# A change to a kernel

A Trainium2 kernel in raw Bass. Each change is traced through the code before it is run; then its result is given, and at the end why.

## The inputs

From the reference program:

~~~python
D_MODEL = 2048
BATCH = 1
SEQ = 256
DEPTH = 1
D_HGRN = D_MODEL // 2
HGRN_HEAD_DIM = 128
HGRN_HEADS = D_HGRN // HGRN_HEAD_DIM
D_CONV = D_MODEL - D_HGRN
D_MIX = D_HGRN + D_CONV
CONV_WIDTH = 3
CHUNK = 64
D_FF = -(-8 * D_MODEL // (3 * 256)) * 256
EPS = 1e-6
SPLIT_SIZES = (D_HGRN, D_HGRN, D_HGRN, D_HGRN, D_HGRN, D_CONV, D_CONV, D_CONV)
D_IN_PROJ = sum(SPLIT_SIZES)
SPLIT_OFFSETS = [int(o) for o in np.cumsum(SPLIT_SIZES)[:-1]]
N_HEADS_MLA = 8
Q_LORA_RANK = 512
KV_LORA_RANK = 512
QK_NOPE_DIM = 128
QK_ROPE_DIM = 64
QK_HEAD_DIM = QK_NOPE_DIM + QK_ROPE_DIM
V_HEAD_DIM = 128
MLA_WIDTH = N_HEADS_MLA * V_HEAD_DIM
N_HEADS_SB = 8
SB_HEAD_DIM = 128
SB_WIDTH = N_HEADS_SB * SB_HEAD_DIM
D_FF_2 = -(-8 * D_MODEL // (3 * 256)) * 256
D_IN = Q_LORA_RANK + KV_LORA_RANK + QK_ROPE_DIM + 3 * SB_WIDTH + 2 * D_MODEL
Q_BLOCK = 128
ROPE_THETA = 10000.0
_drawn_inputs = setup_inputs
def setup_inputs(seed=0):
    out = dict(first_inputs(seed))
    for name, value in second_inputs(seed + 1).items():
        if name != "x":
            out[name + "_2"] = value
    return out
def setup_inputs(seed=0):
    import zlib
    import numpy as np
    out = dict(_drawn_inputs(seed))
    spreads = {}
    factors = {'hgrn_norm_w': 6.934,
     'ffn_norm_w': 4.356,
     'final_norm_w': 2.677,
     'g_norm1_2': 7.138,
     'g_norm2_2': 4.209,
     'g_q_latent_2': 8.0,
     'g_kv_latent_2': 8.0,
     'g_q_head_2': 8.0,
     'g_k_head_2': 8.0}
    for name, (base, spread) in spreads.items():
        noise = np.random.default_rng([zlib.crc32(name.encode()), seed]).standard_normal(out[name].shape)
        drawn = base * np.exp(spread * noise) if base else spread * noise
        out[name] = __import__('jax').numpy.asarray(drawn.astype(out[name].dtype))
    for name, factor in factors.items():
        out[name] = (out[name] * factor).astype(out[name].dtype)
    return out
~~~

## The kernel

This version passes the check below. Parts that the changes do not touch are left out, as marked.

~~~python
from contextlib import ExitStack
import numpy as np
import concourse.bass as bass
from concourse import mybir
F32 = mybir.dt.float32
F32R = mybir.dt.float32r
U8 = mybir.dt.uint8
ALU = mybir.AluOpType
ACT = mybir.ActivationFunctionType
AX_X = mybir.AxisListType.X
ds = bass.ds
P = 128
S = 256
TT = S // P
D = 2048
KT = D // P
NB = 512
CK = 2
# ... lines 19 to 21 left out
DH = 1024
HEADS = DH // P
FF = 5632
FKT = FF // P
GH_HEADS = 2
GROUPS = HEADS // GH_HEADS
GW = GH_HEADS * P
LEVELS = 7
NOPE, ROPE, VD = 128, 64, 128
QH = NOPE + ROPE
LAT = 512
C_PE, C_SB, C_GA = 2 * LAT, 2 * LAT + ROPE, 2 * LAT + ROPE + 3 * DH
# ... lines 34 to 58 stand in the diff
        (r > t).astype(np.float32),
        np.ones((P, P), np.float32),
        before, np.ones((P, P), np.float32), before,
        (r % 32 == t % 32).astype(np.float32),
    ], 1)
    causal = np.where(t <= r, 0.0, -1e30)
# ... lines 65 to 71 stand in the diff
class Count:
    def __init__(self, eng, sem):
        self.eng, self.sem, self.n, self.shift = eng, sem, 0, 0
    def done(self, ins):
        ins.then_inc(self.sem, 1)
        self.n += 1
        self.eng.wait_ge(self.sem, self.n + self.shift)
# ... lines 79 to 83 left out
def build_program(nc, a, out):
    V, A, T = nc.vector, nc.scalar, nc.tensor
    with ExitStack() as ctx:
        def sb(name, shape, dt=F32, stack=ctx):
            return stack.enter_context(nc.sbuf_tensor(name, shape, dt))
        def sem(name):
            return ctx.enter_context(nc.semaphore(name))
        ada = sb("ada", [P, ADA * 4])
        raw = sb("raw", [P, RING, CK, NB])
        hi = sb("hi", [P, RING, CK, NB], F32R)
        lo = sb("lo", [P, RING, CK, NB], F32R)
# ... lines 95 to 109 stand in the diff
            m_gk = sb("m_gk", [P, ROPE], stack=use)
        ada_acc = sb("ada_acc", [P, NB])
        bada = sb("bada", [P, ADA * 4])
        cact = sb("cact", [P, KT])
        small = sb("small", [P, 6, 32])
        mod = sb("mod", [P, KT])
        ident = plain[:, 0:P]
        after = plain[:, P:2 * P]
# ... lines 118 to 148 left out
        with ExitStack() as use:
            xn = sb("xn", [P, TT, D], stack=use)
            stage = sb("stage", [P, 2, CK, S], stack=use)
            with ExitStack() as inner:
                wrow = sb("wrow", [P, D], stack=inner)
            with ExitStack() as inner:
                ada_ring3 = sb("ada_ring3", [P, ADA_RING, CK, NB], stack=inner)
# ... lines 156 to 170 stand in the diff
            h_c = sb("h_c", [P, 4 * P], stack=use)
            h_o = sb("h_o", [P, 4 * P], stack=use)
            h_sq = sb("h_sq", [P, 4 * P], stack=use)
        with ExitStack() as use:
# ... lines 175 to 183 left out
        with ExitStack() as use:
# ... lines 185 to 213 left out
            y_b = sb("y_b", [P, HEADS, S], stack=use)
        with ExitStack() as use:
            acc = use.enter_context(nc.psum_tensor("acc", [P, 2, TT, NB], F32))
            tp = use.enter_context(nc.psum_tensor("tp", [P, 2, NB], F32))
# ... lines 218 to 224 stand in the diff
        s_piece = [sem(f"x_piece{j}") for j in range(4)]
        s_ident, s_gain = sem("ident_loaded"), sem("gain_loaded")
        raw_ready = [sem(f"raw_ready{k}") for k in range(RING)]
        hi_ready, lo_ready = sem("hi_ready"), sem("lo_ready")
        chunk_used = sem("chunk_used")
        acc_free = [sem("acc_free0"), sem("acc_free1")]
        ada_ready = [sem(f"ada_ready{k}") for k in range(ADA_RING)]
        ada_used, ada_summed, ada_col, ada_kept = sem("ada_used"), sem("ada_summed"), sem("ada_col"), sem("ada_kept")
# ... lines 233 to 245 left out
        CH, BL = {}, {}
# ... lines 247 to 258 left out
        def sp_chunk(sp, c, i, per, src, n=NB):
            if c >= RING or later(i):
                sp.wait_ge(lo_ready, i * per + c - RING + 1)
# ... lines 262 to 273 left out
        def pe_chunk(pe, c, i, per, into, kt, first, last, n=NB, left=(op_hi, op_lo), half=None):
# ... lines 275 to 294 left out
        def sp_pairs(sp, name, n, src, also=None):
# ... lines 296 to 415 left out
        def dve_operand(dve, cd, g0, n, kt0, only=None):
# ... lines 417 to 510 left out
        def dve_ada_at(dve, cd, n, ring, before=True):
# ... lines 512 to 517 left out
        def pe_ada_at(pe, n, before=True):
# ... lines 519 to 521 left out
        s_tr, s_cols, s_cact = sem("setup_transposed"), sem("setup_columns"), sem("setup_c")
        s_table = sem("tables_loaded")
# ... lines 524 to 560 left out
                row += 1
            pool.dma_start(rows[0:96, 1], a["b_ada_2"][0].rearrange("(m p) -> m p", p=P)).then_inc(s_const, 16)
# ... lines 563 to 569 stand in the diff
            T.transpose(aux[:, 0, 0:16], rows[0:16, 0], ident[0:16, 0:16]).then_inc(s_tr, 1)
        def pe_columns(pe):
            pe.wait_ge(s_const, 11 * 16)
            T.transpose(aux[:, 1, 0:C_END], rows[0:C_END, 0], ident[0:C_END, 0:C_END])
            T.transpose(aux[:, 0, P:P + 96], rows[0:96, 1], ident[0:96, 0:96]).then_inc(s_tr, 1)
        def act_start(act):
            act.dma_start(ident, a["k_plain"][:, 0:P]).then_inc(s_ident, 16)
# ... lines 577 to 579 left out
        def act_columns(act):
            act.wait_ge(s_tr, 2)
            A.activation(cact[:], aux[:, 1, C_C:C_C + KT], ACT.Silu).then_inc(s_cact, 1)
        def dve_start(dve):
            V.memset(small[:, 4, 0:1], 0.0).then_inc(s_zero, 1)
            dve.wait_ge(s_tr, 1)
            V.tensor_copy(cols[:, 0:16], aux[:, 0, 0:16]).then_inc(s_cols, 1)
        def dve_columns(dve):
# ... lines 588 to 599 stand in the diff
            return ins
        def act_in1_readout(act, b):
# ... lines 602 to 604 left out
            act_scaled(act, IN1[b][0], acc[:, b % 2], IN1[b][1]).then_inc(acc_free[b % 2], 1)
        def act_in1(act):
            for c in range(32):
                if c == 0:
                    act_chunk(act, CH["in1"], 0, 32)
                    act.wait_ge(s_cols, 1)
# ... lines 611 to 632 left out
        def dve_in1(dve, cd):
            for c in range(32):
# ... lines 635 to 645 left out
                if c == 12:
                    norm_end(dve, cd, 0)
# ... lines 648 to 655 stand in the diff
                    dve_ada(dve, cd, A_IN1, 0, ADA_AT[c - 16], ada_ring0)
                if c == 27:
# ... lines 658 to 664 stand in the diff
                    pe.wait_ge(s_first, 16)
                elif g % 2 == 0 or g == 1:
# ... lines 667 to 670 left out
            for b in range(4):
                if b >= 2:
                    pe.wait_ge(acc_free[b % 2], 1)
                for k in range(8):
                    if b == 0:
                        if 0 < k < 7:
                            operand(k + 1)
                        pe.wait_ge(op_ready, OG["h1"] + k + 1)
# ... lines 679 to 692 stand in the diff
        def sp_rec(sp):
            for g in range(GROUPS):
# ... lines 695 to 699 left out
        def act_rec_gates(act, g):
# ... lines 701 to 709 stand in the diff
            act.wait_ge(h_sem["abs"], g + 1)
            A.activation(h_g[:], h_g[:], ACT.Exp, scale=-1.0).then_inc(h_sem["exp"], 1)
            act.wait_ge(h_sem["exp"], g + 1)
            A.activation(h_g[:], h_g[:], ACT.Ln, bias=1.0).then_inc(h_sem["ln"], 1)
        def act_rec_keys(act, g):
            act.wait_ge(h_sem["k"], g * 2 + 1)
            A.activation(h_k[:], h_k[:], ACT.Exp, scale=-1.0).then_inc(h_sem["k"], 1)
        def act_rec_readout(act, n):
# ... lines 718 to 738 stand in the diff
                    act_chunk(act, rec_chunk(g, k), 0, 4 * RC)
                    if k == 1:
                        if g:
                            act_rec_readout(act, 3 * g - 1)
                        else:
# ... lines 744 to 751 stand in the diff
                        if k == 16:
# ... lines 753 to 761 left out
        def dve_rec_keys(dve, cd, g):
            if g == 0:
                dve.wait_ge(acc_free[0], 2)
            if g == 2:
                dve.wait_ge(h_sem["blk"], 4)
            cd.done(V.tensor_copy(h_q[:], PR(0, g)))
            dve.wait_ge(h_sem["ln"], g + 1)
            for t in range(TT):
                ins = V.scalar_tensor_tensor(out=h_k[:, t], in0=zz(g)[:, t], scalar=0.0, in1=h_g[:, t], op0=ALU.max, op1=ALU.add)
                if t == 0:
                    cd.done(ins)
# ... lines 773 to 797 stand in the diff
                cd.done(V.copy_predicated(h_a[:].rearrange("p (x n) -> p x n", x=4), mk, aux[:, s % 2].rearrange("p (x n) -> p x n", x=4)))
# ... lines 799 to 821 stand in the diff
            sq = h_sq[:].rearrange("p (x n) -> p x n", x=4)
            cd.done(V.tensor_tensor(sq, o_heads, o_heads, ALU.mult))
            cd.done(V.tensor_reduce(ss, sq, AX_X, ALU.add))
            cd.done(V.tensor_scalar(v, ss, 1.0 / P, EPS, ALU.mult, ALU.add))
            V.reciprocal(r, v).then_inc(h_sem["var"], 1)
        def dve_rec_y(dve, cd, g):
            v, y, tmp = (small[:, j, 0:4] for j in (1, 3, 4))
            dve.wait_ge(h_sem["root"], g + 1)
            cd.done(V.tensor_tensor(tmp, y, y, ALU.mult))
            cd.done(V.tensor_tensor(tmp, tmp, v, ALU.mult))
            cd.done(V.tensor_scalar(tmp, tmp, -0.5, 1.5, ALU.mult, ALU.add))
            cd.done(V.tensor_tensor(y, y, tmp, ALU.mult))
            cd.done(V.tensor_tensor(o_heads, o_heads, y.unsqueeze(2).to_broadcast([P, 4, P]), ALU.mult))
# ... lines 835 to 842 stand in the diff
                    dve_chunk(dve, rec_chunk(g, k), 0, 4 * RC)
# ... lines 844 to 848 left out
                    if k == 3:
# ... lines 850 to 865 stand in the diff
                        if k == 17:
# ... lines 867 to 926 stand in the diff
                    ins = T.matmul(aux[:, s % 2, x4 * P:(x4 + 1) * P], kd[:, x4 * P:(x4 + 1) * P],
# ... lines 928 to 934 stand in the diff
                    pe.wait_ge(h_sem["blk"], 5)
                if g == GROUPS - 1:
# ... lines 937 to 946 left out
            for g in range(GROUPS):
                last = g == GROUPS - 1
                pe.wait_ge(h_sem["k"], g * 2 + 2)
                if g:
                    pe.wait_ge(h_sem["copied"], g)
                transposed(g, 0)
                transposed(g, 1)
                for k in range(RC):
                    if k == 0:
                        if g:
                            pe.wait_ge(h_sem["blk"], 3 * g - 1)
                        else:
                            pe.wait_ge(acc_free[0], 2)
# ... lines 960 to 982 stand in the diff
                            pe_conv(pe, 1)
# ... lines 984 to 987 left out
        cv = {n: sem("conv_" + n) for n in ("u", "tr", "evac", "y", "zero")}
# ... lines 989 to 991 left out
        def conv_bank(m):
            return (tp if m < CV_HALF else aux)[:, m % 2]
        def pe_conv(pe, m):
# ... lines 995 to 1001 stand in the diff
            for j, src in enumerate((cc, cb)):
                for t in range(TT):
                    ins = T.transpose(conv_bank(m)[:, (2 * j + t) * P:(2 * j + t + 1) * P], src[:, t, m * P:(m + 1) * P], ident)
            ins.then_inc(cv["tr"], 1)
        def act_conv(act, m):
            if m == 0:
                act.wait_ge(cv["zero"], 1)
            act.wait_ge(cv["tr"], m + 1)
# ... lines 1010 to 1014 left out
        def dve_conv_input(dve, half):
            dve.wait_ge(h_sem["blk"], 9 if half == 0 else 11)
            c = slice(half * NB, (half + 1) * NB)
            V.tensor_tensor(cc[:, :, c], cc[:, :, c], ch[:, :, c], ALU.mult).then_inc(cv["u"], 1)
        def dve_conv(dve, cd, m):
# ... lines 1020 to 1027 left out
            V.tensor_tensor(l, y, h.bitcast(F32), ALU.subtract).then_inc(cv["y"], 1)
        WK = (4, 5, 0, 1, 2, 3, 6, 7)
        LEFT = (((op2_hi, op2_lo), 0), ((op2_hi, op2_lo), 2)) + tuple(((op_hi, op_lo), kt) for kt in (0, 2, 4, 6, 12, 14))
        def sp_out1(sp):
            for c in range(32):
                b, k = c // 8, c % 8
# ... lines 1034 to 1040 stand in the diff
            for c in range(32):
                if c == 3:
                    act_rec_readout(act, 3 * GROUPS - 1)
# ... lines 1044 to 1080 left out
        def pe_out1(pe, ahead):
# ... lines 1082 to 1084 left out
            for c in range(32):
# ... lines 1086 to 1088 left out
                        pe.wait_ge(h_sem["blk"], 3 * GROUPS - 1 + b)
# ... lines 1090 to 1098 left out
                left, kt = LEFT[k]
                pe_chunk(pe, CH["out1"] + c, 0, 32, acc[:, b % 2], kt, k == 0, k == 7, left=left)
                if c == 0:
                    pe.wait_ge(h_sem["copied"], GROUPS)
# ... lines 1103 to 1202 left out
        def dve_product(dve, n, i, roots=None):
# ... lines 1204 to 1207 left out
            if later(i):
                dve.wait_ge(f["tr"], i)
# ... lines 1210 to 1217 left out
            dve.sem_inc(acc_free[p1])
        def dve_turn(dve, n, i):
            V.transpose(f_g[:].rearrange("p t n -> p (t n)"), f_a[:].rearrange("p t n -> p (t n)")).then_inc(ff[n]["tr"], 1)
        def dve_gu(dve, cd, n, feed, roots=None, begun=None):
# ... lines 1222 to 1224 left out
            def pair(i, with_ada):
                if with_ada and not isinstance(i, int):
                    cd.enter(i, 1, 9)
                for m in range(2):
                    for k in range(8):
# ... lines 1230 to 1237 left out
                        if roots and not later(i) and m == 1 and k == 3:
                            norm_end(dve, cd, roots)
                            for t in range(TT):
                                dve.sem_inc(norm_ready)
# ... lines 1242 to 1244 left out
                            dve_turn(dve, n, i - 1)
                        if with_ada:
# ... lines 1247 to 1252 stand in the diff
        def pe_gu(pe, n, feed):
            name = f"gu{n}"
            def at(with_ada):
                def f(i, k):
                    if with_ada:
# ... lines 1258 to 1263 stand in the diff
                pe_ada(pe, A_DN1 - 1, 0)
        STEPS = 44
        DN1_ADA = 5 * 8
# ... lines 1267 to 1276 stand in the diff
        def sp_dn(sp, n, w):
            for j in range(STEPS):
# ... lines 1279 to 1307 left out
        def dve_dn(dve, cd, n, lo_done, readout, roots=None):
            f, c0 = ff[n], CH[f"dn{n}"]
            for j in range(STEPS):
                q, kc = dn_at(j)
                dve.wait_ge(f["sp"], j + 1)
                V.tensor_tensor(f_lo[:, j % 2], hid[:, 2 * kc:2 * kc + 2, :], f_hi[:, j % 2].bitcast(F32), ALU.subtract).then_inc(lo_done, 1)
# ... lines 1314 to 1430 left out
        C2 = CH["in2"]
        G_UP, G_SB, G_GATE, G_PP, G_OUT, G_END = (CH[n] - C2 for n in ("up", "in2b", "in2c", "pp", "out2", "gu2"))
# ... lines 1433 to 1503 left out
        yb_split = sem("stick_out_split")
# ... lines 1505 to 1508 left out
        added, tail = sem("added"), sem("last_scaled")
# ... lines 1510 to 1552 left out
        def act_fetch(act, g):
# ... lines 1554 to 1560 left out
            two = slice(2 * g, 2 * g + 2)
# ... lines 1562 to 1768 left out
        def dve_second(dve, cd, out_readout):
            merged = lambda g: dve_operand(dve, cd, OG["merged"], 8, 0, only=[g])
            after = dve_second_steps(dve, "in2", xw2)
            for G in range(G_END):
# ... lines 1773 to 1796 left out
                if G == G_UP + 6:
# ... lines 1798 to 1802 left out
                    dve_rope_sums(cd, m_kr[:].unsqueeze(2), 1).then_inc(ml["kp"], 1)
# ... lines 1804 to 1807 left out
                if G in (G_UP + 9, G_UP + 10):
                    t = G - G_UP - 9
                    dve.wait_ge(ml["sq"], 1)
                    V.tensor_reduce(small[:, 0, 8 * t:8 * t + 8], q_sq[:, t].rearrange("p (h n) -> p h n", h=HEADS), AX_X, ALU.add).then_inc(ml["sum"], 1)
# ... lines 1812 to 1814 left out
                if G == G_UP + 13:
                    dve_rope_sums(cd, qv[:, :, :, NOPE:QH], HEADS).then_inc(ml["q"], 1)
# ... lines 1817 to 1820 left out
                if G == G_SB + 2:
# ... lines 1822 to 1828 left out
                    dve.sem_inc(ml["root"])
                for g in range(GROUPS):
                    if 3 <= G - mla_at(g) <= 10:
# ... lines 1832 to 1837 stand in the diff
                        done2(dve, 23)
                    for k in (2 * (G - G_PP - 2), 2 * (G - G_PP - 2) + 1):
                        dve_split_to(cd, op_hi[:, HEADS + CK * k:HEADS + CK * k + CK], op_lo[:, HEADS + CK * k:HEADS + CK * k + CK],
                                     y_b[:, CK * k:CK * k + CK], yb_split)
                n = ENDS.get(G - 3)
                if n is not None and 24 <= n < 32:
# ... lines 1844 to 1846 left out
                    dve.wait_ge(acc_free[bank2(23)], freed2(23))
                    V.tensor_tensor(mine, mine, acc[:, p], ALU.mult).then_inc(acc_free[p], 1)
                    if half:
                        dve.wait_ge(acc_free[p], freed2(n))
                        dve.wait_ge(acc_free[bank2(n - 1)], freed2(n - 1))
                        V.tensor_tensor(gate_cols(j), gate_cols(j), mine, ALU.add).then_inc(gated, 1)
# ... lines 1853 to 1863 left out
        def pe_latent(pe, j):
# ... lines 1865 to 1872 left out
            ins.then_inc(lt["tr"], 1)
        def pe_key_rope(pe):
            pe.wait_ge(acc_free[bank2(2)], freed2(2))
# ... lines 1876 to 1878 left out
            ins.then_inc(lt["tr"], 1)
# ... lines 1880 to 1974 left out
        def pe_second(pe, h2):
            n = 0
            for G in range(G_END):
# ... lines 1978 to 1987 left out
                elif G < G_SB:
                    k = (G - G_UP) % 2
                    kt = CK * k + (0 if G - G_UP < 6 else 4)
                    pe.wait_ge(lt["split"], kt // 2 + 1)
# ... lines 1992 to 1995 left out
                elif G < G_OUT:
                    k = (G - G_PP) % 4
                    if (G - G_PP) % 8 < 4:
                        pe.wait_ge(ml["op"], GROUPS)
                        pe_chunk(pe, c, 0, 4, into, CK * (k % 2), k == 0, k == 3, left=(ya_hi[k // 2], ya_lo[k // 2]))
                    else:
                        pe.wait_ge(yb_split, k + 1)
# ... lines 2003 to 2016 left out
                for g in range(GROUPS):
                    if 0 <= G - mla_at(g) <= 7:
# ... lines 2019 to 2024 stand in the diff
                if G in (G_OUT - 2, G_OUT - 1):
# ... lines 2026 to 2031 left out
        def _(sp):
# ... lines 2033 to 2041 left out
            for j in range(3):
                sp.wait_ge(added, 5 + j + 1)
                sp.dma_start(out[0][:, j * NB:(j + 1) * NB].rearrange("(t p) n -> p t n", p=P), x[:, :, j * NB:(j + 1) * NB]).then_inc(s_out, 16)
            for t in range(TT):
                sp.wait_ge(added, 9 + t)
# ... lines 2047 to 2071 left out
        def _(dve):
# ... lines 2073 to 2081 left out
            def readout2(name, q0):
                def f(i, m):
# ... lines 2084 to 2092 left out
                    if j == 3:
                        for t in range(TT):
# ... lines 2095 to 2100 left out
                            V.tensor_tensor(x[:, t, c], x[:, t, c], gt_tmp[:, t], ALU.add).then_inc(added, 1)
                        dve.sem_inc(acc_free[p])
                        dve.wait_ge(added, q0 + j + TT)
                        return
                    V.tensor_tensor(gt_tmp[:], acc[:, p], gt_row[:, c].unsqueeze(1).to_broadcast([P, TT, NB]), ALU.mult).then_inc(acc_free[p], 1)
                    dve.wait_ge(acc_free[p], (BL[name] + j) // 2 + 1)
                    V.tensor_tensor(x[:, :, c], x[:, :, c], gt_tmp[:], ALU.add).then_inc(added, 1)
                    dve.wait_ge(added, q0 + j + 1)
# ... lines 2109 to 2122 left out
        def _(pe):
# ... lines 2124 to 2128 left out
            def ffn1_feed(k):
                if k < 7:
                    b = BL["out1"] + (k + 1) // 2
                    pe.wait_ge(acc_free[b % 2], b // 2 + 1)
# ... lines 2133 to 2139 left out
        def _(pool):
            pool_row_loads(pool)
            pool.wait_ge(chunk_used, CH["dn1"] + 8)
            pool.dma_start(wrow[:], a["final_norm_w"].unsqueeze(0).to_broadcast([P, D])).then_inc(s_row, 16)
            pool.wait_ge(op_ready, OG["h2"] + 8)
            pool.dma_start(m_const[:], a["k_mla"]).then_inc(m_load, 16)
            pool.dma_start(m_pos[:], a["positions_2"][0].rearrange("(t p) -> p t", p=P), allow_slow_non_contiguous=True).then_inc(m_load, 16)
# ... lines 2147 to 2159 stand in the diff
    nc = bacc.Bacc("TRN2", target_bir_lowering=False, num_devices=1)
    arrays = {name: np.ascontiguousarray(v) for name, v in inputs.items()}
# ... lines 2162 to 2169 left out
~~~

## The check

Each version is built for the chip and then run in the instruction-level simulator with its race detector on. The run must end, and the outputs must be finite and agree with the reference within bounds. A version can fail by a data race, a semaphore race, a deadlock, NaN or inf, wrong values, a read of memory that it has not written, or a refusal by the build. The simulator fills memory that was never written with NaN and refuses most reads of bytes that still belong to an earlier tile. The race detector takes semaphore waits and drains, with what follows from them, as order. Queue order serves between TensorE's matmuls and transposes, except in the row-tile case below; on another engine it does not order a compute instruction's write after an earlier compute instruction's read, whatever the distance. It also counts as data races, when nothing orders them, two engines on one PSUM bank and 32-partition quadrant, reads included; two matmuls from different row tiles of one tiling mode into one bank and quadrant; and two Pool instructions in which different Q7 cores both read or both write the same 16 partitions, the cores being counted from each operand's start partition. A wait on an engine's compute instruction covers its earlier compute instructions. Most reads of SBUF or PSUM bytes last written under another tensor's name are refused, padding included.

## Change 1, to the kernel above

~~~diff
--- before.py
+++ after.py
@@ -34,25 +34,14 @@
 C_KV = HEADS * QH
 TRI = 3 * P
 ADA = 6 * D // NB
-def level_matrices():
+def level_masks():
     r = np.arange(P)[:, None]
     t = np.arange(P)[None, :]
-    fwd, bwd, masks = [], [], []
-    for l in range(LEVELS):
-        h = P >> (l + 1)
-        border = t // (2 * h) * (2 * h) + h
-        right = t >= border
-        fwd.append(np.where(right, (r >= border) & (r <= t), (r > t) & (r < border)))
-        bwd.append(np.where(right, (r >= border) & (r < t), (r >= t) & (r < border)))
-        masks.append((r // (2 * h) == t // (2 * h)) & (r // h != t // h))
-    masks.append(r == t)
-    fwd = fwd[:6] + [fwd[6], r > t, fwd[6], r <= t]
-    bwd = bwd[:6] + [bwd[6], r >= t, bwd[6], r < t]
-    return np.concatenate(fwd + bwd, 1).astype(np.float32), np.concatenate(masks, 1).astype(np.float32)
+    masks = [(r // (2 << s) == t // (2 << s)) & (r >> s != t >> s) for s in range(LEVELS)]
+    return np.concatenate(masks, 1).astype(np.float32)
 def shape_constants():
     r = np.arange(P)[:, None]
     t = np.arange(P)[None, :]
-    levels, masks = level_matrices()
     before = (r < t).astype(np.float32)
     plain = np.concatenate([
         (r == t).astype(np.float32),
@@ -65,7 +54,7 @@
     half = ROPE // 2
     freqs = np.float32(10000.0) ** (-np.arange(half, dtype=np.float32) / np.float32(half))
     mla = np.concatenate([causal, np.zeros((P, P)), causal, np.tile(freqs, (P, 1))], 1).astype(np.float32)
-    return {"k_levels": levels, "k_masks": masks, "k_plain": plain, "k_mla": mla}
+    return {"k_masks": level_masks(), "k_plain": plain, "k_mla": mla}
 C_ATTN, C_FFN, C_GN1, C_GN2, C_C, C_CONV, C_GQL, C_GKV, C_HN, C_GQH, C_GKH, C_END = 0, 16, 32, 48, 64, 80, 104, 108, 112, 120, 121, 122
 def later(i):
     return not isinstance(i, int) or i > 0
@@ -95,15 +84,14 @@
         op_hi = sb("op_hi", [P, KT, S], F32R)
         op_lo = sb("op_lo", [P, KT, S], F32R)
         with ExitStack() as use:
-            h_e = sb("h_e", [P, 2, 2, 4 * P], stack=use)
+            h_w = sb("h_w", [P, 4 * 4 * P], stack=use)
             h_kd = sb("h_kd", [P, 2, 4 * P], stack=use)
             h_qd = sb("h_qd", [P, 2, 4 * P], stack=use)
         x = sb("xres", [P, TT, D])
         plain = sb("plain", [P, 7 * P])
-        with ExitStack() as use:
-            ya_hi = [sb(f"ya_hi{j}", [P, HEADS // 2, S], F32R, stack=use) for j in range(2)]
-        levels = sb("levels", [P, 20 * P], F32R)
-        masks = sb("masks", [P, 8 * P], U8)
+        ya_hi = [sb(f"ya_hi{j}", [P, HEADS // 2, S], F32R) for j in range(2)]
+        masks = sb("masks", [P, LEVELS * P], U8)
+        masks_end = sb("masks_end", [P, P], U8)
         cols = sb("cols", [P, C_END])
         with ExitStack() as use:
             m_gq = sb("m_gq", [P, ROPE], stack=use)
@@ -156,15 +144,11 @@
             gt_row = sb("gt_row", [P, D], stack=use)
         with ExitStack() as use:
             rows = sb("rows", [P, 2, P], stack=use)
-            levels_in = sb("levels_in", [P, 20 * P], stack=use)
-            masks_in = sb("masks_in", [P, 8 * P], stack=use)
+            masks_in = sb("masks_in", [P, LEVELS * P], stack=use)
         with ExitStack() as use:
-            with ExitStack() as inner:
-                h_g = sb("h_g", [P, TT, 2, GW], stack=inner)
-            g_hi = sb("g_hi", [P, TT, 2, GW], F32R, stack=use)
+            h_g = sb("h_g", [P, TT, 2, GW], stack=use)
             h_k = sb("h_k", [P, TT, 2, GW], stack=use)
             h_q = sb("h_q", [P, TT, GW], stack=use)
-            g_lo = sb("g_lo", [P, TT, 2, GW], F32R, stack=use)
             h_qT = sb("h_qT", [P, 4 * P], stack=use)
             h_kT = sb("h_kT", [P, 2, 4 * P], stack=use)
             h_a = sb("h_a", [P, 4 * P], stack=use)
@@ -218,7 +202,6 @@
             aux = use.enter_context(nc.psum_tensor("aux", [P, 2, NB], F32))
         with ExitStack() as use:
             below = use.enter_context(nc.psum_tensor("below", [P, TT, NB], F32))
-            ex = use.enter_context(nc.psum_tensor("ex", [P, 4, NB], F32))
         banks = ctx.enter_context(nc.psum_tensor("banks", [P, 8, NB], F32))
         s_const = sem("const_loaded")
         s_first, s_zero = sem("x_first_columns"), sem("zero_written")
@@ -563,7 +546,6 @@
         def act_table_loads(act):
             act.dma_start(plain[:, P:], a["k_plain"][:, P:]).then_inc(s_table, 16)
             act.dma_start(masks_in[:], a["k_masks"]).then_inc(s_table, 16)
-            act.dma_start(levels_in[:], a["k_levels"]).then_inc(s_table, 16)
         def pe_start(pe):
             pe.wait_ge(s_ident, 16)
             pe.wait_ge(s_gain, 16)
@@ -588,12 +570,9 @@
             dve.wait_ge(s_tr, 2)
             V.tensor_copy(cols[:, 16:C_END], aux[:, 1, 16:C_END]).then_inc(s_cols, 1)
             V.tensor_copy(bada[:], aux[:, 0, P:P + 96]).then_inc(s_cols, 1)
-        def dve_tables(dve, part):
-            dve.wait_ge(s_table, 3 * 16)
-            if part == 0:
-                V.tensor_copy(masks[:], masks_in[:]).then_inc(s_cols, 1)
-            else:
-                V.tensor_copy(levels[:], levels_in[:]).then_inc(s_cols, 1)
+        def dve_tables(dve):
+            dve.wait_ge(s_table, 2 * 16)
+            V.tensor_copy(masks[:], masks_in[:]).then_inc(s_cols, 1)
         def act_scaled(act, dst0, src, func):
             for t in range(TT):
                 ins = A.activation(proj[:, t, dst0:dst0 + NB], src[:, t], func, scale=r0[:, t:t + 1])
@@ -648,8 +627,8 @@
                     cd.done(V.tensor_copy(r0, small[:, 3, 0:TT]))
                     for t in range(TT):
                         dve.sem_inc(norm_ready)
-                if c in (11, 13):
-                    dve_tables(dve, (c - 11) // 2)
+                if c == 11:
+                    dve_tables(dve)
                 if c >= 16 and c - 16 in ADA_AT:
                     if ADA_AT[c - 16] == 0:
                         dve.wait_ge(s_cact, 1)
@@ -658,7 +637,6 @@
                     dve_rec_keys(dve, cd, 0)
                 if c == 29:
                     dve_rec_gates(dve, cd, 0)
-                    dve_rec_split(dve, 0)
         def pe_in1(pe):
             def operand(g):
                 if g == 0:
@@ -679,14 +657,19 @@
                     pe_chunk(pe, CH["in1"] + 8 * b + k, 0, 32, acc[:, b % 2], CK * k, k == 0, k == 7)
                     if b == 0 and k == 3:
                         pe_columns(pe)
-        h_sem = {n: sem("rec_" + n) for n in ("abs", "exp", "ln", "k", "split", "tr", "trq", "x", "e", "d", "s", "a", "o", "var", "root", "blk", "copied", "alone", "y")}
+        h_sem = {n: sem("rec_" + n) for n in ("abs", "exp", "ln", "k", "gates", "tr", "trq", "x", "e", "d", "s", "a", "o", "var", "root", "blk", "copied", "alone", "y")}
         def PR(c0, g):
             return proj[:, :, ds(g * GW + c0, GW)]
         def zz(g):
             return proj[:, :, DH:3 * DH].rearrange("p t (d n) -> p t d n", d=2)[:, :, :, ds(g * GW, GW)]
-        NX = LEVELS + 3
         ST = LEVELS + 1
-        XS = ST // 2
+        W_AS, W_AP, W_BS, W_BP = (j * 4 * P for j in range(4))
+        def strided(ap, first, *dims):
+            return bass.AP(ap.tensor, ap.offset + first, [list(ap.ap[0])] + [list(d) for d in dims])
+        def two_halves(ap, first, apart, h):
+            return strided(ap, first, (apart, 2), (2 * h, 4 * P // (2 * h)), (1, h))
+        def two_edges(ap, first, apart, h):
+            return strided(ap, first, (apart, 2), (2 * h, 4 * P // (2 * h)), (0, h))
         RC = 24
         def rec_chunk(g, k):
             return CH["in1b"] + RC * g + k
@@ -701,9 +684,9 @@
             if g == 0:
                 for p in range(2):
                     act.wait_ge(acc_free[p], 1)
-                act.wait_ge(s_cols, 5)
+                act.wait_ge(s_cols, 4)
             else:
-                act.wait_ge(h_sem["x"], XS * g)
+                act.wait_ge(h_sem["gates"], g)
             if g == 2:
                 act.wait_ge(h_sem["blk"], 3)
             A.activation(h_g[:], zz(g), ACT.Abs).then_inc(h_sem["abs"], 1)
@@ -718,21 +701,18 @@
             c0, func = REC[n // 3][n % 3]
             act.wait_ge(chunk_used, CH["in1b"] + 8 * (n + 1))
             act_scaled(act, c0, acc[:, 1 if n % 3 == 2 else 0], func).then_inc(h_sem["blk"], 1)
-        def act_rec_e(act, g, s):
-            act.wait_ge(h_sem["x"], XS * g + s // 2 + 1)
-            if s >= 2:
-                act.wait_ge(h_sem["d"], 4 * (ST * g + s - 1))
-            elif g:
-                act.wait_ge(h_sem["d"], 4 * ST * g)
+        def act_rec_factors(act, g):
+            if g:
+                act.wait_ge(h_sem["d"], 3 * ST * g)
             else:
                 act.wait_ge(tp_ready, OG["h1"] + 8)
-            A.activation(h_e[:, s % 2].rearrange("p d (t h n) -> p (d t) h n", t=TT, h=GH_HEADS),
-                         ex.rearrange("p b (h l n) -> p b h l n", h=GH_HEADS, l=2)[:, :, :, s % 2, :], ACT.Exp).then_inc(h_sem["e"], 1)
+            for d, first in ((0, W_AP), (1, W_BS)):
+                act.wait_ge(h_sem["x"], 2 * g + d + 1)
+                A.activation(h_w[:, first:first + 4 * P], tp[:, d], ACT.Exp).then_inc(h_sem["e"], 1)
         def act_rec_root(act, g):
             act.wait_ge(h_sem["var"], g + 1)
             A.activation(small[:, 3, 0:4], small[:, 2, 0:4], ACT.Sqrt).then_inc(h_sem["root"], 1)
         def act_rec(act):
-            E_AT = {6: (0, 1), 8: (2, 3), 10: (4,), 11: (5,), 14: (6,), 15: (7,)}
             for g in range(GROUPS):
                 last = g == GROUPS - 1
                 for k in range(RC):
@@ -744,8 +724,8 @@
                             act_in1_readout(act, 3)
                     if k == 2 and g:
                         act_rec_root(act, g - 1)
-                    for s in E_AT.get(k, ()):
-                        act_rec_e(act, g, s)
+                    if k == 6:
+                        act_rec_factors(act, g)
                     if k in (9, 17):
                         act_rec_readout(act, 3 * g + (k - 9) // 8)
                     if not last:
@@ -773,25 +753,21 @@
             ins.then_inc(h_sem["k"], 1)
         def dve_rec_gates(dve, cd, g):
             for t in range(TT):
-                cd.done(V.scalar_tensor_tensor(out=zz(g)[:, t], in0=zz(g)[:, t], scalar=0.0, in1=h_g[:, t], op0=ALU.min, op1=ALU.subtract))
-            for t in range(TT):
-                cd.done(V.tensor_scalar(g_hi[:, t], zz(g)[:, t], 1.0, None, ALU.mult))
-        def dve_rec_split(dve, g):
-            for t in range(TT):
-                ins = V.tensor_tensor(g_lo[:, t], zz(g)[:, t], g_hi[:, t].bitcast(F32), ALU.subtract)
-            ins.then_inc(h_sem["split"], 1)
+                ins = V.scalar_tensor_tensor(out=zz(g)[:, t], in0=zz(g)[:, t], scalar=0.0, in1=h_g[:, t], op0=ALU.min, op1=ALU.subtract)
+            ins.then_inc(h_sem["gates"], 1)
         def dve_trq(dve, g, j):
             dst = (h_qT[:], h_kT[:, 0], h_kT[:, 1])[j]
             dve.wait_ge(h_sem["tr"], g * 3 + j + 1)
             V.tensor_copy(dst, tp[:, j % 2]).then_inc(h_sem["trq"], 1)
-        def dve_eye(dve, cd, g):
-            dve.wait_ge(h_sem["s"], g * (ST + 1) + 1)
-            dve.sem_inc(h_sem["alone"])
-            eye = masks[:, LEVELS * P:(LEVELS + 1) * P].unsqueeze(1).to_broadcast([P, 4, P])
-            cd.done(V.copy_predicated(h_a[:].rearrange("p (x n) -> p x n", x=4), eye, aux[:, 1].rearrange("p (x n) -> p x n", x=4)))
-            dve.sem_inc(h_sem["a"])
+        diag = small[:, 5, 16:20]
+        def dve_diagonal(dve, cd, g):
+            dve.wait_ge(h_sem["k"], g * 2 + 2)
+            tk = h_sq[:].rearrange("p (t n) -> p t n", t=TT)
+            cd.done(V.tensor_tensor(tk, h_k[:, :, 0], h_k[:, :, 1], ALU.add))
+            cd.done(V.tensor_tensor(tk, tk, h_q[:], ALU.mult))
+            cd.done(V.tensor_reduce(diag, h_sq[:].rearrange("p (x n) -> p x n", x=4), AX_X, ALU.add))
         def dve_keep(dve, cd, g, s):
-            dve.wait_ge(h_sem["s"], g * (ST + 1) + s + 2)
+            dve.wait_ge(h_sem["s"], g * ST + s + 1)
             if s < LEVELS:
                 dve.sem_inc(h_sem["alone"])
                 mk = masks[:, s * P:(s + 1) * P].unsqueeze(1).to_broadcast([P, 4, P])
@@ -799,23 +775,34 @@
                 dve.sem_inc(h_sem["a"])
             else:
                 V.tensor_copy(h_c[:], aux[:, s % 2]).then_inc(h_sem["a"], 1)
-        def dve_decay(dve, g, s):
-            dve.wait_ge(h_sem["e"], ST * g + s + 1)
-            dve.wait_ge(h_sem["s"], g * (ST + 1) + max(s, 1))
-            kd, qd, e = h_kd[:, s % 2], h_qd[:, s % 2], h_e[:, s % 2]
-            if s < LEVELS:
-                h = P >> (s + 1)
-                left, right = ((lambda ap, j=j, h=h: ap.rearrange("p (b two h) -> p b two h", two=2, h=h)[:, :, j, :]) for j in range(2))
-            else:
-                left, right = (lambda ap: ap[:, 0:GW]), (lambda ap: ap[:, GW:2 * GW])
-            V.tensor_tensor(left(kd), left(h_kT[:, 0]), left(e[:, 0]), ALU.mult).then_inc(h_sem["d"], 1)
-            V.tensor_tensor(right(kd), right(h_kT[:, 1]), right(e[:, 1]), ALU.mult).then_inc(h_sem["d"], 1)
-            V.tensor_tensor(right(qd), right(h_qT[:]), right(e[:, 0]), ALU.mult).then_inc(h_sem["d"], 1)
-            V.tensor_tensor(left(qd), left(h_qT[:]), left(e[:, 1]), ALU.mult).then_inc(h_sem["d"], 1)
+        def dve_decay(dve, cd, g, s):
+            if s == 0:
+                dve.wait_ge(h_sem["e"], 2 * g + 2)
+            if g or s >= 2:
+                dve.wait_ge(h_sem["s"], g * ST + max(s - 1, 0))
+            kd, qd = h_kd[:, s % 2], h_qd[:, s % 2]
+            h = 1 << s if s < LEVELS else GW
+            V.tensor_tensor(two_halves(kd, 0, h, h), two_halves(h_kT[:], 0, 4 * P + h, h), two_halves(h_w[:], W_AS, W_BP - W_AS + h, h),
+                            ALU.mult).then_inc(h_sem["d"], 1)
+            left, right = ((lambda ap, j=j: ap.rearrange("p (b two h) -> p b two h", two=2, h=h)[:, :, j, :]) for j in range(2))
+            V.tensor_tensor(right(qd), right(h_qT[:]), right(h_w[:, W_AP:W_AP + 4 * P]), ALU.mult).then_inc(h_sem["d"], 1)
+            V.tensor_tensor(left(qd), left(h_qT[:]), left(h_w[:, W_BS:W_BS + 4 * P]), ALU.mult).then_inc(h_sem["d"], 1)
+        def dve_widen(dve, cd, s):
+            h = 1 << s
+            outer = two_halves(h_w[:], W_AS, W_BP - W_AS + h, h)
+            cd.done(V.tensor_tensor(outer, outer, two_edges(h_w[:], W_AP + 2 * h - 1, W_BS - W_AP - 2 * h + 1, h), ALU.mult))
+            inner = two_halves(h_w[:], W_AP + h, W_BS - W_AP - h, h)
+            cd.done(V.tensor_tensor(inner, inner, two_edges(h_w[:], W_AP + h - 1, W_BS - W_AP + 1, h), ALU.mult))
         o_heads = h_o[:].rearrange("p (x n) -> p x n", x=4)
         def dve_copied(dve, g):
             dve.wait_ge(h_sem["o"], g + 1)
-            V.tensor_copy(h_o[:], tp[:, 0]).then_inc(h_sem["copied"], 1)
+            v = PR(3 * DH, g)
+            for x4 in range(4):
+                t, h = x4 // 2, x4 % 2
+                c = slice(x4 * P, (x4 + 1) * P)
+                ins = V.scalar_tensor_tensor(out=h_o[:, c], in0=v[:, t, h * P:(h + 1) * P], scalar=diag[:, x4:x4 + 1],
+                                             in1=tp[:, 0, c], op0=ALU.mult, op1=ALU.add)
+            ins.then_inc(h_sem["copied"], 1)
         def dve_rec_norm(dve, cd, g):
             dve.wait_ge(h_sem["copied"], g + 1)
             ss, v, r = (small[:, j, 0:4] for j in (0, 1, 2))
@@ -835,8 +822,9 @@
             dve.wait_ge(h_sem["blk"], 1 if g < 2 else 6)
             V.tensor_tensor(PR(4 * DH, g), PR(4 * DH, g), h_o[:].rearrange("p (t n) -> p t n", t=TT), ALU.mult).then_inc(h_sem["y"], 1)
         def dve_rec(dve, cd):
-            D_AT = {6: (0, 1), 8: (2,), 10: (3,), 12: (4,), 14: (5,), 16: (6,), 18: (7,)}
-            dve.wait_ge(s_cols, 5)
+            cd.done(V.memset(h_a[:], 0.0))
+            D_AT = {6: 0, 7: 1, 9: 2, 11: 3, 13: 4, 15: 5, 16: 6, 18: 7}
+            dve.wait_ge(s_cols, 4)
             for g in range(GROUPS):
                 last = g == GROUPS - 1
                 for k in range(RC):
@@ -850,16 +838,17 @@
                         if g < 3:
                             dve_ada_keep(dve, A_IN1 + g, 0)
                         dve_trq(dve, g, 2)
-                        dve.wait_ge(h_sem["trq"], g * 4 + 3)
-                        V.tensor_tensor(h_kd[:, 1], h_kT[:, 0], h_kT[:, 1], ALU.add).then_inc(h_sem["trq"], 1)
                     if k == 4 and g:
                         dve_rec_y(dve, cd, g - 1)
                     if k == 5:
-                        dve_eye(dve, cd, g)
+                        dve_diagonal(dve, cd, g)
+                        cd.done(V.memset(strided(h_w[:], W_AS, (W_BP - W_AS, 2), (1, 4 * P)), 1.0))
                     if k >= 8 and k % 2 == 0:
                         dve_keep(dve, cd, g, k // 2 - 4)
-                    for s in D_AT.get(k, ()):
-                        dve_decay(dve, g, s)
+                    if k in D_AT:
+                        dve_decay(dve, cd, g, D_AT[k])
+                        if D_AT[k] < LEVELS:
+                            dve_widen(dve, cd, D_AT[k])
                     if g < 2 and k in ADA_REC:
                         dve_ada(dve, cd, A_REC + g, 0, ADA_REC[k], ada_ring0)
                     if not last:
@@ -867,60 +856,42 @@
                             dve_rec_keys(dve, cd, g + 1)
                         if k == 19:
                             dve_rec_gates(dve, cd, g + 1)
-                        if k == 21:
-                            dve_rec_split(dve, g + 1)
                         if k == 23:
                             dve_copied(dve, g)
                     else:
                         if k == 7:
                             dve_conv_input(dve, 0)
                         if k == 15:
-                            dve.wait_ge(h_sem["x"], XS * GROUPS)
+                            dve.wait_ge(h_sem["tr"], 3 * GROUPS)
                             V.memset(cv_u[:], 0.0).then_inc(cv["zero"], 1)
                         if 19 <= k < 23:
                             dve_conv(dve, cd, k - 19)
                         if k == 23:
                             dve_conv_input(dve, 1)
         def pe_rec(pe):
-            pe.wait_ge(s_cols, 5)
+            pe.wait_ge(s_cols, 4)
             def transposed(g, j):
                 if j == 2:
-                    pe.wait_ge(h_sem["trq"], g * 4 + 1)
+                    pe.wait_ge(h_sem["trq"], g * 3 + 1)
                 for x4 in range(4):
                     t, h = x4 // 2, x4 % 2
                     src = (h_q[:, t], h_k[:, t, 0], h_k[:, t, 1])[j]
                     ins = T.transpose(tp[:, j % 2, x4 * P:(x4 + 1) * P], src[:, h * P:(h + 1) * P], ident)
                 ins.then_inc(h_sem["tr"], 1)
-            def exponents(g, j):
-                if j == 0:
-                    pe.wait_ge(h_sem["split"], g + 1)
-                    pe.wait_ge(h_sem["trq"], g * 4 + 3)
-                    if g:
-                        pe.wait_ge(h_sem["blk"], 3 * g)
-                    else:
-                        pe.wait_ge(acc_free[1], 2)
-                if g or j:
-                    pe.wait_ge(h_sem["e"], ST * g + 2 * j)
+            def gates_turned(g):
+                pe.wait_ge(h_sem["gates"], g + 1)
+                pe.wait_ge(h_sem["trq"], g * 3 + 3)
                 for d in range(2):
-                    for t in range(TT):
-                        lev = d * NX + (2 * j if j < 3 else LEVELS - 1 + 2 * t)
-                        for h in range(GH_HEADS):
-                            for part, gg in enumerate((g_hi, g_lo)):
-                                ins = T.matmul(ex[:, 2 * d + t, h * GW:(h + 1) * GW], gg[:, t, d, h * P:(h + 1) * P],
-                                               levels[:, lev * P:(lev + 2) * P], start=part == 0, stop=part == 1)
-                ins.then_inc(h_sem["x"], 1)
-            def eye(g):
-                pe.wait_ge(h_sem["trq"], g * 4 + 4)
-                if g:
-                    pe.wait_ge(h_sem["a"], g * (ST + 1))
-                pe.wait_ge(ada_kept, min(g + 1, 3))
-                for x4 in range(4):
-                    ins = T.matmul(aux[:, 1, x4 * P:(x4 + 1) * P], h_kd[:, 1, x4 * P:(x4 + 1) * P],
-                                   h_qT[:, x4 * P:(x4 + 1) * P], start=True, stop=True)
-                ins.then_inc(h_sem["s"], 1)
+                    for x4 in range(4):
+                        t, h = x4 // 2, x4 % 2
+                        ins = T.transpose(tp[:, d, x4 * P:(x4 + 1) * P], zz(g)[:, t, d, h * P:(h + 1) * P], ident)
+                    ins.then_inc(h_sem["x"], 1)
             def scores(g, s):
-                pe.wait_ge(h_sem["d"], 4 * (ST * g + s + 1))
-                pe.wait_ge(h_sem["a"], g * (ST + 1) + max(s, 1))
+                pe.wait_ge(h_sem["d"], 3 * (ST * g + s + 1))
+                if g or s >= 2:
+                    pe.wait_ge(h_sem["a"], g * ST + max(s - 1, 0))
+                if s == 1:
+                    pe.wait_ge(ada_kept, min(g + 1, 3))
                 kd, qd = h_kd[:, s % 2], h_qd[:, s % 2]
                 for x4 in range(4):
                     y4 = x4 if s < LEVELS else (x4 + 2) % 4
@@ -928,7 +899,7 @@
                                    qd[:, y4 * P:(y4 + 1) * P], start=True, stop=True)
                 ins.then_inc(h_sem["s"], 1)
             def output(g):
-                pe.wait_ge(h_sem["a"], (g + 1) * (ST + 1))
+                pe.wait_ge(h_sem["a"], (g + 1) * ST)
                 if g < 2:
                     pe.wait_ge(acc_free[1], 2)
                 else:
@@ -960,23 +931,21 @@
                     if k == 8:
                         pe.wait_ge(h_sem["blk"], 3 * g + 1)
                     if k == 16:
-                        pe.wait_ge(h_sem["e"], ST * (g + 1))
+                        if g:
+                            pe.wait_ge(h_sem["blk"], 3 * g)
+                        else:
+                            pe.wait_ge(acc_free[1], 2)
                     pe_chunk(pe, rec_chunk(g, k), 0, 4 * RC, acc[:, k // 16], CK * (k % 8), k % 8 == 0, k % 8 == 7)
                     if k == 1:
                         if g < 3:
                             if g:
-                                pe.wait_ge(h_sem["a"], g * (ST + 1))
+                                pe.wait_ge(h_sem["a"], g * ST)
                             pe_ada(pe, A_IN1 + g, 0)
                         transposed(g, 2)
                     if k == 3:
-                        exponents(g, 0)
-                        eye(g)
-                    if k == 5:
-                        exponents(g, 1)
+                        gates_turned(g)
                     if 5 <= k <= 19 and k % 2:
                         scores(g, (k - 5) // 2)
-                    if k in (7, 11):
-                        exponents(g, 2 if k == 7 else 3)
                     if last:
                         if k == 16:
                             pe_conv(pe, 0)
@@ -995,7 +964,7 @@
             if m in (0, CV_HALF):
                 pe.wait_ge(cv["u"], 1 + m // CV_HALF)
             if m == CV_HALF:
-                pe.wait_ge(h_sem["a"], GROUPS * (ST + 1))
+                pe.wait_ge(h_sem["a"], GROUPS * ST)
                 pe.wait_ge(h_sem["blk"], 3 * GROUPS)
             elif m >= 2:
                 pe.wait_ge(cv["y"], m - 1)
@@ -1034,7 +1003,7 @@
                 sp_chunk(sp, CH["out1"] + c, 0, 32, w_out[WK[k]][:, :, b * NB:(b + 1) * NB])
                 if c in (5, 7, 10, 15):
                     if c == 5:
-                        sp.wait_ge(h_sem["a"], GROUPS * (ST + 1))
+                        sp.wait_ge(h_sem["a"], GROUPS * ST)
                     x_piece(sp, (5, 7, 10, 15).index(c))
         def act_out1(act):
             scale = col(C_HN)
@@ -1247,6 +1216,9 @@
                             ada_at(i, 8 * m + k)
                         elif n == 2 and isinstance(i, int) and 8 * m + k == 2:
                             dve_ada_keep(dve, ADA - 1, 0)
+                        elif n == 2 and isinstance(i, int) and 8 * m + k == 6:
+                            dve.wait_ge(added, 5)
+                            dve_row(dve, 1)
                 if with_ada and not isinstance(i, int):
                     cd.leave(10 if n == 1 else 3)
             gu_turns(dve, n, pair)
@@ -1258,6 +1230,8 @@
                         pe_ada_at(pe, A_GU1 if n == 1 else A_GU2, before=False)(i, k)
                     elif n == 2 and isinstance(i, int) and k == 1:
                         pe_ada(pe, ADA - 1, 0)
+                    elif n == 2 and isinstance(i, int) and k == 5:
+                        pe_row(pe, 1, 80)
                 return f
             gu_turns(pe, n, lambda i, with_ada: pe_pair(pe, name, i, at(with_ada), feed=feed))
             if n == 1:
@@ -1267,10 +1241,17 @@
         def dn_at(j):
             return j // 22, j % 22
         row_out, row_in = sem("gate_row_stored"), sem("gate_row_spread")
+        row_turned, row_kept = sem("gate_row_transposed"), sem("gate_row_kept")
         gate_rows = nc.dram_tensor("gate_rows", (2, D), F32, kind="Internal").ap()
-        def pool_row_out(pool, n, base):
-            pool.wait_ge(ada_kept, base // 4 + 4)
-            pool.dma_start(gate_rows[n].rearrange("(k p) -> p k", p=P), ada[:, base:base + KT], allow_slow_non_contiguous=True).then_inc(row_out, 16)
+        def pe_row(pe, n, base):
+            pe.wait_ge(ada_kept, base // 4 + 4)
+            T.transpose(aux[0:KT, 0, 0:P], ada[:, base:base + KT], ident).then_inc(row_turned, 1)
+        def dve_row(dve, n):
+            dve.wait_ge(row_turned, n + 1)
+            V.tensor_copy(gt_row[0:KT, 0:P], aux[0:KT, 0, 0:P]).then_inc(row_kept, 1)
+        def pool_row_out(pool, n):
+            pool.wait_ge(row_kept, n + 1)
+            pool.dma_start(gate_rows[n].rearrange("(k p) -> k p", p=P), gt_row[0:KT, 0:P]).then_inc(row_out, 16)
         def pool_row_in(pool, n):
             pool.wait_ge(row_out, 16 * n + 16)
             pool.dma_start(gt_row[:], gate_rows[n].unsqueeze(0).to_broadcast([P, D])).then_inc(row_in, 16)
@@ -1832,6 +1813,9 @@
                         dve_mla(dve, cd, g, G - mla_at(g))
                     if 6 <= G - stick_at(g) <= 12:
                         dve_stick(dve, cd, g, G - stick_at(g))
+                if G == G_PP + 8:
+                    dve.wait_ge(yb_split, HEADS // CK)
+                    dve_row(dve, 0)
                 if G in (G_PP + 2, G_PP + 3):
                     if G == G_PP + 2:
                         dve.wait_ge(sk["op"], GROUPS)
@@ -2019,6 +2003,8 @@
                         pe_mla(pe, g, G - mla_at(g))
                     if 3 <= G - stick_at(g) <= 11:
                         pe_stick(pe, g, G - stick_at(g))
+                if G == G_PP + 7:
+                    pe_row(pe, 0, 32)
                 for j in (0, 1):
                     if G - (G_PP + 9 + 8 * j) in (0, 1):
                         pe_merged(pe, 2 * j + G - (G_PP + 9 + 8 * j))
@@ -2147,13 +2133,9 @@
             pool.wait_ge(ada_col, A_GU2)
             pool.dma_start(m_gq[:], a["g_q_head_2"][:, NOPE:QH].to_broadcast([P, ROPE])).then_inc(m_gain, 16)
             pool.dma_start(m_gk[:], a["g_k_head_2"][:, NOPE:QH].to_broadcast([P, ROPE])).then_inc(m_gain, 16)
-            pool_row_out(pool, 0, 32)
-            pool.wait_ge(yb_split, HEADS // CK)
-            pool.wait_ge(lo_ready, C2 + G_PP + 8)
-            pool_row_in(pool, 0)
-            pool_row_out(pool, 1, 80)
-            pool.wait_ge(added, 5)
-            pool_row_in(pool, 1)
+            for n in range(2):
+                pool_row_out(pool, n)
+                pool_row_in(pool, n)
 def kernel(**inputs):
     import concourse.bacc as bacc
     from concourse.bass_utils import run_bass_kernel_spmd
~~~

### Trace

1. Hunks in order.
- `level_masks`, `shape_constants`: `k_levels` goes; masks shrink to 7 blocks of 128, level s having blocks of `1 << s`, finest first.
- SBUF: `h_e` becomes `h_w` [P, 2048]; `ya_hi` leaves its ExitStack; `levels`, `levels_in`, `g_hi`, `g_lo` go; `masks_end` [P, P] U8 appears.
- PSUM `ex` goes; `s_table` target 48 becomes 32; one `s_cols` increment goes (5 becomes 4).
- `dve_tables` at c 11 only; `dve_rec_split` goes; semaphore `split` becomes `gates`.
- `strided`, `two_halves`, `two_edges`: hand-built access patterns on `h_w`, `h_kT`, `h_kd`.
- `act_rec_factors` reads `tp` banks 0 and 1 into `h_w`; `x` counts 2 per group, `e` 2, `d` 24, `s` 8, `a` 8.
- `dve_diagonal` replaces the eye matmul, through `h_sq` and `small[:, 5, 16:20]`.
- `dve_decay` has three products; `dve_widen` updates `h_w` in place.
- `dve_copied` adds the diagonal term into `h_o`.
- `gates_turned` transposes `zz(g)` into `tp`.
- Gate rows: `pe_row`, `dve_row`, aux bank 0, `gt_row[0:16]`, two new semaphores.

2. Tables and space. `act_table_loads` now issues two loads of 16, so 32 is exact. The `s_cols` increments printed are 1, 2 and 1, total 4, matching the three changed waits. `h_w` is 2048 floats, as was `h_e`. `ya_hi` gains its own 8 KiB where `levels` held 10 KiB, so no growth is visible. `masks_end` is never read.

3. Do the hand-built patterns address what they should? W_AS = 0, W_AP = 512, W_BS = 1024, W_BP = 1536. For s = 0, h = 1, the first decay product takes `h_w` elements 0, 2, 4 ... (left halves of AS) and 1537, 1539 ... (right halves of BP), against `h_kT` 0, 2 ... and 513, 515 .... Left keys belong to the forward direction and right keys to the backward one, as in the old code. For s = 7, h = 256, the block count is 512 / 512 = 1. The largest index is 1536 + 511 = 2047. All steps stay inside the row, and dim 0 keeps `ap.ap[0]`, as the Trainium skill's SBUF page demands of an operand's partitions. Addresses hold.

4. Is the recurrence right? AS and BP start at 1.0 and AP, BS at exp(gate). At h = 1 the forward pair decays by AP of the right element, the backward pair by BS of the left, agreeing with the old `r >= border & r <= t` and its mirror. In `dve_widen`, AS left is multiplied by AP at offset 2h-1 and BP right by BS at offset 0. Then AP right takes AP at h-1 and BS left takes BS at h. The outer update uses edge values before the inner one changes them, as it must. After s = 6, each block of 128 is one token tile, and s = 7 joins the two tiles with `y4` swapped. Values are right.

5. Can the counts deadlock? Group 0: `gates` reaches 1, `trq` 3, then `x` 1 and 2, `e` 1 and 2, decay s = 0 sets `d` 3, scores(0) sets `s` 1, keep 0 sets `a` 1. Middle: decay s = 2 at k = 9 waits `s` >= 1; scores(2) waits `d` >= 9 and `a` >= 1, which keep 0 at k = 8 provides. Last: keep 7 at k = 22 waits `s` 8; `output` waits `a` 8. In group 1, scores(0) waits `a` >= 8 and factors wait `d` >= 24. Each increment precedes its waiter.

6. Does `tp` collide? `gates_turned` waits for all three evacuations (`trq` 3). ACT reads bank 0 after `x` 1 while PE may write bank 1, which is a different bank. `output` waits for `a`, behind `e`. Closed for the printed lines.

7. Is the DVE ordered with itself on `h_w`? For k = 6, `dve_decay` with s = 0 issues product 1:
`two_halves(h_w[:], W_AS, W_BP - W_AS + h, h), ALU.mult).then_inc(h_sem["d"], 1)`.
It reads AS at 0, 2, ..., 510 and BP at 1537, ..., 2047. Two more products follow, reading right AP and left BS. None is followed by a DVE wait: `then_inc` only signals PE and ACT.

8. Next on the same queue, from `dve_rec`: `if D_AT[k] < LEVELS: dve_widen(dve, cd, D_AT[k])`. Its first instruction is `outer = two_halves(h_w[:], W_AS, W_BP - W_AS + h, h)` followed by `cd.done(V.tensor_tensor(outer, outer, two_edges(...), ALU.mult))`. The output is exactly the pattern product 1 read. `cd.done` waits after the instruction has been issued, so that wait protects the next instruction, `inner`, and not `outer` itself. The waits inside `dve_decay` (`e`, `s`) stand before product 1. Between product 1 and `outer` there are only two products and no wait.

9. Can queue order save it? The check says that on engines other than TensorE queue order does not order a write after an earlier read, whatever the distance. The Trainium skill's VectorE page likewise says that the DRAIN gap is not a data-visibility fence. Could another wait imply it? The counter `cd` was last waited for before product 1. The `d` semaphore is waited for by PE in `scores` and ACT in `act_rec_factors`, and DVE learns of it through `s` only in a later step: decay s = 1 at k = 7 takes no `s` wait in group 0, and keep 0 at k = 8 comes after. So `outer` is unordered with product 1's read. A middle trip, s = 3 at k = 11, repeats it with h = 8; the last, s = 6 at k = 16, with h = 64.

10. Does `inner` have the same gap with products 2 and 3? It writes AP right and BS left, which those read; but `cd.done` on `outer` was waited for, and a wait on an engine's compute instruction covers its earlier compute instructions. That one is ordered. The same holds for the 1.0 memset in the next group, which follows many completed waits.

11. Remaining places. `dve_diagonal` waits `k` and completes each step. `dve_rec_gates` writes disjoint t without a shared element. `dve_copied` writes disjoint column blocks of `h_o`. `dve_row` reads aux bank 0 after `row_turned`; neighbouring users of that bank are partly in left-out lines.

12. Weighing: space, values and counts come out sound. The one certain fault is the first write of `dve_widen` over `h_w` elements that the unwaited decay product reads, present on all seven levels of all four groups. The forecast is a data race within the Vector engine's own queue.

Verdict before the run: it fails with a data race (chance of passing: 7 in 100).

### Result

The version passed the check. It also gave the right result on a Trainium2 chip.

## Why change 1 passed

A near version read memory that it had not written, or went out of bounds:

~~~text
RuntimeError: Attempt to read data for sbuf tensor cols (id: 21) accessed memory that's potentially conflicting with
  - ya_hi0 (line 77, 
~~~

From that version to this one:

~~~diff
--- before.py
+++ after.py
@@ -90,6 +90,5 @@
         x = sb("xres", [P, TT, D])
         plain = sb("plain", [P, 7 * P])
-        with ExitStack() as use:
-            ya_hi = [sb(f"ya_hi{j}", [P, HEADS // 2, S], F32R, stack=use) for j in range(2)]
+        ya_hi = [sb(f"ya_hi{j}", [P, HEADS // 2, S], F32R) for j in range(2)]
         masks = sb("masks", [P, LEVELS * P], U8)
         masks_end = sb("masks_end", [P, P], U8)
~~~

The easiest break is memory placement. Before the change, `ya_hi` sat in an `ExitStack` that closed at once, and `levels` reused its bytes: `ya_hi` needs 2 × 4096 = 8192 bytes per partition, `levels` filled 10240. With `levels` gone, the following tensors slide into that space: `masks` (896 bytes) and `masks_end` (128) end at 1024, so `cols` likely starts 1024 bytes into `ya_hi0`. Which read of `cols` was refused is not printed. The near version's message names exactly `cols` and `ya_hi0`. Allocating `ya_hi` without `stack=use` gives it its own bytes. The deciding rule, from the check, refuses most reads of bytes last written under another tensor's name.

The result also needs a zero diagonal in `h_a`: the seven masks cover every off-diagonal entry, `V.memset(h_a[:], 0.0)` leaves the diagonal zero, and `dve_copied` adds the diagonal term.

The reported write in `dve_widen` over bytes that `dve_decay` read was not flagged. No message says why. It may matter that `outer` itself reads every element it writes, so its own read is the latest one there; that is not run. The simulator pass does not prove the order. The Trainium skill's VectorE page measures stale reads only for read-after-write and describes in-order starts; the chip run was right.

The trace in hindsight. The facts in steps 7 and 8 hold; step 12 went wrong in treating the `outer` write as certainly flagged. The missing wait is real in the printed lines, and the stated check rule reads against it, but the run contradicts the certainty. Step 9 also stretched the skill's warning: "not a data-visibility fence" concerns reads of earlier writes, not writes after earlier reads. What remained untested was whether an instruction that reads its own output range, `V.tensor_tensor(outer, outer, ...)`, is judged like a plain write; the printed code alone does not settle that.

Step 2 noted that `ya_hi` leaves its stack and that `levels` held 10 KiB, but asked only about growth. It never asked which tensors shared those bytes, where the near version fails. Adding 896 and 128 against 4096 shows `cols` landing inside `ya_hi0`.

No step visited `cd.done(V.memset(h_a[:], 0.0))`, though the removed `dve_eye` used to write the diagonal. The counts in steps 3 to 5 hold.

To carry over. When a change deletes a tensor allocated straight after a closed `ExitStack`, work out in bytes which later tensors move into the released space and whether they are still read once the earlier tensor is written.
